# A change to a kernel

A Trainium2 kernel in Tile. Each change is traced through the code before it is run; then its result is given, and at the end why.

## The inputs

From the reference program:

~~~python
D_MODEL = 1024
BATCH = 1
SEQ = 256
DEPTH = 1
D_MIX = D_MODEL
D_LRU = D_MIX // 2
D_ATTN = D_MIX - D_LRU
N_LRU_BLOCKS = 8
LRU_BLOCK = D_LRU // N_LRU_BLOCKS
CONV_WIDTH = 4
LRU_C = 8.0
N_HEADS = 8
HEAD_DIM = D_ATTN // N_HEADS
MOBA_BLOCK = 256
MOBA_TOPK = 3
Q_CHUNK = 32
REL_BUCKETS = 32
REL_MAX_DIST = 128
N_GROUPS = 4
EXPERTS_PER_GROUP = 8
N_EXPERTS = N_GROUPS * EXPERTS_PER_GROUP
EXPERT_TOPK = 2
D_EXPERT = 256
MOE_ROWS = 128
LN_EPS = 1e-5
DEEPNORM_ALPHA = (2.0 * DEPTH) ** 0.25
DEEPNORM_BETA = (8.0 * DEPTH) ** -0.25
N_MOD = 6
D_IN_PROJ = 2 * D_LRU + 3 * D_ATTN
kernel_name = 'hymba_rglru_moba_hmoe_deepnorm_layer'
~~~

The reference program's inputs, by name, type and shape:

~~~text
x: float32 [1, 256, 1024]
c: float32 [1, 1024]
w_ada: float32 [1, 1024, 6144]
b_ada: float32 [1, 6144]
w_in: float32 [1, 1024, 2560]
conv_w: float32 [1, 4, 512]
conv_b: float32 [1, 512]
w_gate_a: float32 [1, 8, 64, 64]
b_gate_a: float32 [1, 8, 64]
w_gate_x: float32 [1, 8, 64, 64]
b_gate_x: float32 [1, 8, 64]
lru_lambda: float32 [1, 512]
rel_bias: float32 [32, 8]
norm_lru_g: float32 [1, 512]
norm_attn_g: float32 [1, 512]
w_out: float32 [1, 1024, 1024]
ln1_g: float32 [1, 1024]
ln1_b: float32 [1, 1024]
w_router_group: float32 [1, 1024, 4]
b_router_group: float32 [1, 4]
w_router_expert: float32 [1, 1024, 32]
b_router_expert: float32 [1, 32]
w1: float32 [1, 32, 1024, 256]
w3: float32 [1, 32, 1024, 256]
w2: float32 [1, 32, 256, 1024]
ln2_g: float32 [1, 1024]
ln2_b: float32 [1, 1024]
~~~

## The kernel

This version passes the check below. Parts that the changes do not touch are left out, as marked.

~~~python
import math
from contextlib import ExitStack
import numpy as np
import concourse.bass as bass
import concourse.tile as tile
from concourse import mybir
from concourse._compat import with_exitstack
F32 = mybir.dt.float32
F32R = mybir.dt.float32r
BF = mybir.dt.bfloat16
I32 = mybir.dt.int32
U32 = mybir.dt.uint32
AF = mybir.ActivationFunctionType
OP = mybir.AluOpType
AX = mybir.AxisListType
PSUM = bass.MemoryType.PSUM
DRAM = bass.MemoryType.DRAM
S, D = 256, 1024
H, DH = 8, 64
NE, DE = 32, 256
KD = D // 128
# ... lines 22 to 30 left out
NU = 1 + U128 + U64 + U32N
class Pack:
    def __init__(self):
        self.cols, self.at, self.n = [], {}, 0
    def put(self, name, a):
        a = np.asarray(a)
        b = np.zeros((128, a.shape[1]), np.float32)
        b[:a.shape[0]] = a
        self.at[name] = (self.n, a.shape[1])
        self.n += a.shape[1]
        self.cols.append(b)
# ... lines 42 to 48 stand in the diff
    bucket = np.where(n < half, n, np.minimum(big, NB - 1))
    oh = np.zeros((NB + 1, 384))
    oh[bucket, np.arange(384)] = rel >= 0
    oh[NB] = rel < 0
    return oh
# ... lines 54 to 60 stand in the diff
    k.put("seg", np.tile(np.concatenate([(e > 0)] * 3), (128, 1)))
    k.put("p", p[:, None])
def pack_inputs(i):
    a = Pack()
    a.put("c", i["c"].reshape(128, KD))
    a.put("ident", np.eye(128))
    a.put("bcol", i["b_ada"].reshape(48, 128).T)
    p = np.arange(128)
    a.put("iota", np.tile(p, (128, 1)))
    a.put("slot", p[:, None] + 128 * np.arange(NU)[None, :])
    a.put("ubase", np.tile(128 * np.arange(NU), (128, 1)))
# ... lines 72 to 77 stand in the diff
    a.put("par", np.concatenate(par, 0).T)
    b = Pack()
    shape_constants(b)
    wr = np.concatenate([i["w_router_expert"][0], i["w_router_group"][0]], 1)
    b.put("wr", wr.reshape(128, -1))
    b.put("br", np.concatenate([i["b_router_expert"], i["b_router_group"]], 1))
    wg = np.zeros((128, 4, 2, 128), np.float32)
    for g, name in ((0, "w_gate_a"), (1, "w_gate_x")):
        w = i[name][0].reshape(4, 2, 64, 64)
        for s in range(2):
            wg[s * 64:(s + 1) * 64, :, g, s * 64:(s + 1) * 64] = w[:, s].transpose(1, 0, 2)
    wg = np.ascontiguousarray(wg.reshape(128, -1))
    ln = np.concatenate([i["ln1_g"], i["ln1_b"], i["ln2_g"], i["ln2_b"]], 0)
    rb = np.concatenate([i["rel_bias"], np.full((1, H), NEG, np.float32)], 0)
    rb = np.ascontiguousarray(np.concatenate([buckets(), rb], 1).astype(np.float32))
    return a, b, wg, rb, np.ascontiguousarray(ln)
PAR = {"cw": 0, "cb": 16, "ba": 20, "bx": 24, "lam": 28, "gl": 32, "ga": 36}
def arrays_of(inputs):
    i = {k: np.asarray(v) for k, v in inputs.items()}
    a, b, wg, rb, ln = pack_inputs(i)
    r = {k: np.ascontiguousarray(i[k]) for k in ("x", "w_ada", "w_in", "w_out", "w1", "w3", "w2")}
    r["b_ada"] = np.ascontiguousarray(i["b_ada"].reshape(12, 512))
    r["pack_a"], r["pack_b"], r["w_gate"], r["rb"], r["ln"] = a.array(), b.array(), wg, rb, ln
    return r, a.at, b.at
@with_exitstack
def layer(ctx: ExitStack, tc: tile.TileContext, at_a, at_b, x, w_ada, b_ada, w_in, w_out, w1, w3, w2,
          pack_a, pack_b, w_gate, rb, ln, out, dbg=None):
    nc = tc.nc
    te, ve, se, ge, sy = nc.tensor, nc.vector, nc.scalar, nc.gpsimd, nc.sync
# ... lines 107 to 110 left out
    cst = ctx.enter_context(tc.tile_pool(name="cst", bufs=1))
# ... lines 112 to 114 left out
    psa = psc.enter_context(tc.tile_pool(name="psa", bufs=1, space=PSUM, reuse_waits="tile"))
    psp = psc.enter_context(tc.tile_pool(name="psp", bufs=3, space=PSUM, reuse_waits="tile"))
    psx_ = ctx.enter_context(ExitStack())
    psx = psx_.enter_context(tc.tile_pool(name="psx", bufs=4, space=PSUM, side="right", reuse_waits="tile"))
    chain = ctx.enter_context(ExitStack())
    tmp = chain.enter_context(tc.tile_pool(name="tmp", bufs=2, side="right", reuse_waits="tile"))
    ch = chain.enter_context(tc.tile_pool(name="ch", bufs=1, side="right", reuse_waits="tile"))
    mox = ctx.enter_context(tc.tile_pool(name="mox", bufs=1))
    front = ctx.enter_context(ExitStack())
    misc = front.enter_context(tc.tile_pool(name="mis", bufs=1, reuse_waits="tile")).tile([128, 4096], F32, name="misc")
    early = ctx.enter_context(ExitStack())
    split_pool = early.enter_context(tc.tile_pool(name="spl", bufs=1, reuse_waits="tile"))
    ul = split_pool.tile([128, 2, KD, 256], F32R, name="ul")
    arena = cst.tile([128, 28672], F32, name="arena")
    X = arena[:, 20480:28672]
    def slot(i):
        return arena[:, i * 4096:(i + 1) * 4096]
    def t4(i):
        return X[:, 4096 + i * 1024:4096 + (i + 1) * 1024].rearrange("p (a b) -> p a b", a=4)
    turn = [0]
    def bank(pool=None):
        turn[0] += 1
        return (pool or (psx, psp)[turn[0] % 2]).tile([128, 512], F32, name="b")
    def abank():
        return psa.tile([128, 512], F32, name="a")
    xt = ch.tile([128, 2, D], F32, name="xt")
# ... lines 141 to 147 stand in the diff
    def K(name, rows=128):
        o, w = at_b[name]
        return pkb[:rows, o:o + w]
    def P(name, m, n=1):
        o = at_a["par"][0] + PAR[name] + m
        return pka[:, o:o + n]
    ada = w_ada[0].rearrange("(p k) n -> p k n", k=KD)
    win = w_in[0].rearrange("(k p) n -> p k n", p=128)
    wov = w_out[0].rearrange("(k p) n -> p k n", p=128)
    def load(s, src):
        n, w = src.shape[1:]
        t = (slot(s) if isinstance(s, int) else s).rearrange("p (k n) -> p k n", k=n)
        for h in range(2):
            q = slice(h * n // 2, (h + 1) * n // 2)
            sy.dma_start(t[:, q], src[:, q])
        return t
    def load_vec(v, q, s):
        return load(s, ada[:, 4 * q:4 * q + 4, v * D:(v + 1) * D])
    def load_ada(g, q, s):
        return load(s, ada[:, 2 * q:2 * q + 2, g * 2048:(g + 1) * 2048])
    def load_win(j, s):
        return load(s, win[:, :, j * 512:(j + 1) * 512])
    def load_wo(j, s):
        return load(s, wov[:, 4 * j:4 * j + 4])
    se.dma_start(pka, pack_a)
    rbt = misc[:NB + 1, 3072:3464]
# ... lines 174 to 176 left out
    AD, W = {}, {}
# ... lines 178 to 183 left out
    ident = A("ident")
    negh = cst.tile([128, 2], F32, name="negh")
    ve.memset(negh, -0.5)
    ones32 = ch.tile([128, 32], F32, name="ones32")
    ve.memset(ones32, 1.0)
# ... lines 189 to 192 left out
    onesf = ch.tile([128, 128], F32, name="onesf")
    ge.memset(onesf, 1.0)
    oneb = ch.tile([128, 128], BF, name="oneb")
    ge.memset(oneb, 1.0)
    def rstd_of(dst, var):
        ve.tensor_scalar(dst, var, EPS, None, op0=OP.add)
        ge.tensor_tensor(dst, dst, negh[:, :dst.shape[1]], op=OP.pow)
    def stats(src):
        st = tmp.tile([128, 2, 6], F32, name="bst")
        mv = tmp.tile([128, 2], F32, name="bmv", bufs=4)
        rs = tmp.tile([128, 1], F32, name="brs", bufs=4)
        for h in range(2):
            ve.bn_stats(st[:, h], src[h] if isinstance(src, (list, tuple)) else src[:, h * 512:(h + 1) * 512])
        ve.bn_aggr(mv, st)
        rstd_of(rs, mv[:, 1:2])
        return mv, rs
    sil = ch.tile([128, KD], F32, name="sil")
    se.activation(sil, A("c"), AF.Tanh, scale=0.5)
    ve.tensor_scalar(sil, sil, 0.5, 0.5, op0=OP.mult, op1=OP.add)
    ve.tensor_mul(sil, sil, A("c"))
# ... lines 213 to 220 stand in the diff
    nx = ch.tile([128, 2, D], F32, name="nx")
    nxT = [bank(psx) for _ in range(4)]
    for i in range(2):
        mv, rs = stats(xt[:, i])
        ve.tensor_scalar(nx[:, i], xt[:, i], mv[:, 0:1], rs, op0=OP.subtract, op1=OP.mult)
        for k in range(KD):
            te.transpose(nxT[k // 2][:, (k % 2) * 256 + i * 128:(k % 2) * 256 + i * 128 + 128],
                         nx[:, i, k * 128:(k + 1) * 128], ident)
    nT = X[:, 6144:8192].rearrange("p (k t) -> p k t", k=KD)
    for b in range(4):
        q = slice(2 * b, 2 * b + 2)
        n = nxT[b].rearrange("p (k t) -> p k t", k=2)
        se.activation(ul[:, 0, q], n, AF.Copy)
        ve.tensor_copy(nT[:, q], n)
        ve.tensor_sub(ul[:, 1, q], n, ul[:, 0, q])
# ... lines 236 to 242 stand in the diff
    lam = P("lam", 0, 4)
    a_, w_, s_, q_, acc_, r_ = [sp[:, i] for i in range(6)]
    ve.tensor_scalar(a_, lam, -1.0, None, op0=OP.mult)
    ve.tensor_tensor(a_, a_, lam, op=OP.max)
    se.activation(w_, a_, AF.Exp, scale=-1.0)
    ge.tensor_scalar(s_, w_, 2.0, None, op0=OP.add)
    ve.reciprocal(s_, s_)
    ge.tensor_mul(s_, s_, w_)
    ge.tensor_mul(q_, s_, s_)
    ge.memset(acc_, 1.0 / 19)
    for n in range(8, -1, -1):
        ge.tensor_mul(acc_, acc_, q_)
        ge.tensor_scalar(acc_, acc_, 1.0 / (2 * n + 1), None, op0=OP.add)
    ge.tensor_mul(acc_, acc_, s_)
    ve.tensor_scalar(r_, lam, -1.0, 0.0, op0=OP.mult, op1=OP.max)
    ge.tensor_scalar(acc_, acc_, 2.0, None, op0=OP.mult)
    ge.tensor_add(r_, r_, acc_)
    cs = ch.tile([128, 2, 4], F32, name="cs")
    ge.tensor_scalar(cs[:, 0], r_, -0.5 * LRU_C, None, op0=OP.mult)
    ge.tensor_scalar(cs[:, 1], r_, 0.5 * LRU_C, None, op0=OP.mult)
    def vec_cols(v):
        pa = abank()
        for k in range(KD):
            for j in range(4):
                te.matmul(pa[32 * j:32 * j + 32, 0:256], cd[:, k], V1[v, k // 4][:, k % 4, j * 256:(j + 1) * 256],
                          start=(k == 0), stop=(k == KD - 1), skip_group_check=True, tile_position=(0, 32 * j))
        r = tmp.tile([128, 256], F32, name="row", bufs=1)
# ... lines 270 to 278 left out
    def rows_of(w, scale=None):
        units.extend((w, k, scale) for k in range(KD))
    def ahead(n):
        while len(split) < min(n, len(units)):
            w, k, scale = units[len(split)]
# ... lines 284 to 287 left out
            else:
                se.activation(t[:, 0], w[:, k], AF.Copy, scale=scale[:, k:k + 1])
                ve.scalar_tensor_tensor(t[:, 1], w[:, k], scale[:, k:k + 1], t[:, 0], op0=OP.mult, op1=OP.subtract)
            split.append(t)
    def half(bs, m):
        return bs[m // 2][:, (m % 2) * 256:(m % 2) * 256 + 256]
    parts3 = ((0, 0), (0, 1), (1, 0))
    def proj_T(u, pool, after=None):
        bs = [bank(pool) for _ in range(2)]
        for k in range(KD):
            ahead(u + k + 4)
            t = split[u + k]
            for m in range(4):
                for a, b in parts3:
                    te.matmul(half(bs, m), t[:, a, m * 128:(m + 1) * 128], ul[:, b, k], start=(k + m % 2 + a + b == 0),
                              stop=(k == KD - 1 and a == 1), skip_group_check=True)
            if after:
                after(k)
        return bs
    rows_of(W["x"], mod1[:, 1])
    px = proj_T(0, psp)
    W["y"] = load_win(1, 0)
    sy.dma_start(pkb, pack_b)
    rows_of(W["y"])
    p = vec_cols(0)
# ... lines 313 to 319 stand in the diff
    ve.tensor_copy(shd, mod1[:, 0, :, None].to_broadcast([128, KD, 32]))
    def u_part(k):
        se.activation(ul[:, 0, k], nT[:, k], AF.Identity, scale=mod1[:, 1, k:k + 1], bias=mod1[:, 0, k:k + 1])
        (ge if k % 2 else ve).tensor_scalar(nT[:, k], nT[:, k], mod1[:, 1, k:k + 1], mod1[:, 0, k:k + 1], op0=OP.mult,
                                            op1=OP.add)
        ve.tensor_sub(ul[:, 1, k], nT[:, k], ul[:, 0, k])
    u_part(0)
    u_part(1)
    pb = bank(psx)
    for k in range(KD):
        j = k % 4
# ... lines 331 to 340 stand in the diff
        se.activation(xl[:, m], half(px, m), AF.Identity, bias=xb[:, m:m + 1])
    def conv(m):
        se.activation(xc[:, m], xl[:, m], AF.Identity, scale=P("cw", 12 + m), bias=P("cb", m))
        for j in range(1, 4):
            ve.scalar_tensor_tensor(xc[:, m, j:], xl[:, m, :S - j], P("cw", (3 - j) * 4 + m), xc[:, m, j:],
                                    op0=OP.mult, op1=OP.add)
    def after_y(k):
        if k < 6:
            u_part(k + 2)
        if k == 0:
            se.activation(rowx, pb, AF.Copy)
        elif k == 2:
            pb2 = bank(psp)
            for j in range(4):
                te.matmul(pb2[:, j:j + 1], rowx[:, j * 128:(j + 1) * 128], inv32, start=True, stop=True)
            ve.tensor_copy(xb, pb2[:, 0:4])
        elif k < 7 and k > 2:
            shift(k - 3)
        if k > 4:
            conv(k - 5)
    rows_of(W["q"])
    py = proj_T(8, psx, after_y)
    W["v"] = load_win(4, 0)
    gy = nx[:, 1].rearrange("p (m t) -> p m t", m=4)
    for b in range(2):
# ... lines 366 to 384 stand in the diff
        eid = ch.tile([128, NS], F32, name="eid")
        for j in range(NS):
            ve.scalar_tensor_tensor(row, rank, float(RS + j), K("e"), op0=OP.is_equal, op1=OP.mult, accum_out=eid[:, j:j + 1])
        ve.tensor_scalar(eos, eid, 128.0, None, op0=OP.mult)
    stat = ch.tile([128, NE], F32, name="stat")
# ... lines 390 to 408 stand in the diff
    av, tv = t4(0), tha
    a2 = t4(1)
    hs = t4(1)
# ... lines 412 to 417 stand in the diff
                for g in range(2):
                    if m % 2 == 0:
                        pg[g].append(bank(psx))
                    te.matmul(half(pg[g], m), wg[:, m, g], xc[:, m], start=True, stop=True)
            for m in range(4):
                se.activation(tha[:, m], half(pg[0], m), AF.Tanh, scale=0.5, bias=hb[:, m:m + 1])
                se.activation(thx[:, m], half(pg[1], m), AF.Tanh, scale=0.5, bias=hb[:, 4 + m:5 + m])
        elif k == 5:
            for m in range(4):
                se.activation(av[:, m], tha[:, m], AF.Exp, scale=cs[:, 0, m:m + 1], bias=cs[:, 0, m:m + 1])
        elif k == 6:
            for m in range(4):
                se.activation(tv[:, m], tha[:, m], AF.Tanh, scale=cs[:, 1, m:m + 1], bias=cs[:, 1, m:m + 1])
# ... lines 431 to 436 stand in the diff
        elif k == 1:
# ... lines 438 to 443 stand in the diff
        elif k == 6:
            ve.tensor_mul(hs, hs, gy)
    qT = nx[:, 0].rearrange("p (m t) -> p m t", m=4)
    kT = nx[:, 1].rearrange("p (m t) -> p m t", m=4)
    pa1 = abank()
    ada_mm(1, 0, pa1)
    AD[1, 2] = load_ada(1, 2, 1)
    rows_of(W["k"])
    pq = proj_T(16, psp, after_q)
# ... lines 453 to 506 stand in the diff
    def v_part(k):
        ahead(32 + k + 4)
        t = split[32 + k]
        for i in range(2):
            for wa, ua in parts3:
# ... lines 512 to 543 stand in the diff
            k = 4 * part + m
            te.matmul(p, mT[:, k, i * 128:(i + 1) * 128], wo[k // 4][:, k % 4, h * 512:(h + 1) * 512],
                      start=(m == 0), stop=(m == 3))
        return p
    def base(i, h):
        p = wo_mm(i, h, 0)
        sl = slice(h * 512, (h + 1) * 512)
        ve.scalar_tensor_tensor(xt[:, i, sl], p, rl[:, i:i + 1], xt[:, i, sl], op0=OP.mult, op1=OP.add)
    mod2p = mox.tile([128, 2, 8], F32, name="mod2p")
    def mod2_cols(o, rows, lo):
        p = bank(psp)
        for h in range(2):
            for k in range(KD):
                te.matmul(p[64 * h:64 * h + 64, k:k + 1], rows[:, k::KD], sel4[:, lo + h:lo + h + 1],
                          start=True, stop=True, skip_group_check=True, tile_position=(0, 64 * h))
        se.activation(mod2p[:, o], p[:, 0:8], AF.Copy, bias=float(o))
    g1b = X[:, 3072:4096]
    for h in range(2):
# ... lines 562 to 584 stand in the diff
    AD[2, 3] = load_ada(2, 3, last)
    merge = ctx.enter_context(ExitStack())
    merge_pool = merge.enter_context(tc.tile_pool(name="mrg", bufs=1, reuse_waits="tile"))
    mT = merge_pool.tile([128, 8, 256], F32, name="mT")
    lnb = merge_pool.tile([128, 2, D], F32, name="lnb")
    for k in range(4):
        ge.tensor_mul(wo[1][:, k], wo[1][:, k], g1b)
    for i in range(2):
        se.activation(xt[:, i], xt[:, i], AF.Copy, scale=ALPHA)
    for m in range(4):
        ve.tensor_scalar(mT[:, m], hs[:, m], P("gl", m), None, op0=OP.mult)
    lnr = t4(2).rearrange("p a b -> p (a b)")
    sy.dma_start(lnr[0:33:32], ln[0:2])
    pa2 = abank()
    ex = {"w1": w1[0].rearrange("e (p k) f -> (e p) (k f)", k=KD), "w3": w3[0].rearrange("e (p k) f -> (e p) (k f)", k=KD),
          "w2": w2[0].rearrange("e (p k) f -> (e p) (k f)", k=2)}
    srows = []
    def load_static(e, part):
        if not srows:
            srows.extend(nc.values_load(eos[0:1, j:j + 1], engines=[mybir.EngineType.SP], min_val=0, max_val=(NE - 1) * 128)
# ... lines 605 to 676 stand in the diff
        for h in range(2):
            ve.bn_stats(st[:, h], src[:, h * 512:(h + 1) * 512])
        return st, mv
    def bn_end(st, mv):
        rs = tmp.tile([128, 1], F32, name="brs", bufs=4)
# ... lines 682 to 693 stand in the diff
        for h in range(2):
            sl = slice(h * 512, (h + 1) * 512)
            ve.scalar_tensor_tensor(xt[:, i, sl], xt[:, i, sl], mv[:, 0:1], lnb[:, 0, sl], op0=OP.subtract, op1=OP.mult)
# ... lines 697 to 722 stand in the diff
        ge.tensor_scalar(nmr[:, i:i + 1], mv[:, 0:1], rs, -1.0, op0=OP.mult, op1=OP.mult)
        se.activation(n2[:, i], x2[:, i], AF.Identity, scale=rs, bias=nmr[:, i:i + 1])
# ... lines 725 to 758 stand in the diff
    ei = ch.tile([128, 2, 8], U32, name="ei")
    mk = ch.tile([128, 2, NE], F32, name="mk")
    om = ch.tile([128, 2, 2, NE], F32, name="om")
    mb = ch.tile([128, 2, NE], BF, name="mb")
    def top(i):
        ve.max(sm[:, i], lg[:, i, NE:40])
        ve.max_index(gi[:, i], sm[:, i], lg[:, i, NE:40])
        ve.tensor_scalar(mk[:, i], K("grp"), gi[:, i, 0:1], NEG, op0=OP.not_equal, op1=OP.mult)
        ve.tensor_add(mk[:, i], mk[:, i], lg[:, i, :NE])
        ve.max(em[:, i], mk[:, i])
        ve.max_index(ei[:, i], em[:, i], mk[:, i])
        for k in range(2):
# ... lines 771 to 777 stand in the diff
    dump("lg", lg)
    p = bank(psp)
    te.matmul(p[:, 64:96], oneb, mb[:, 0], start=True, stop=False)
    te.matmul(p[:, 64:96], oneb, mb[:, 1], start=False, stop=True)
    te.matmul(p[:, 0:32], trib, mb[:, 0], start=True, stop=True)
    te.matmul(p[:, 32:64], oneb, mb[:, 0], start=True, stop=False)
    te.matmul(p[:, 32:64], trib, mb[:, 1], start=False, stop=True)
    ns = ch.tile([128, NE], F32, name="ns")
    r = ch.tile([128, NE], F32, name="r")
    blk = ch.tile([128, 3, NE], F32, name="blk")
    inc = ch.tile([128, 3, NE], F32, name="inc")
    ve.tensor_sub(ns, p[:, 64:96], stat)
    ve.tensor_scalar(r, ns, 192.0, None, op0=OP.is_gt)
    ve.scalar_tensor_tensor(blk[:, 0], ns, 64.0, r, op0=OP.is_gt, op1=OP.add)
    ve.scalar_tensor_tensor(r, blk[:, 0], -128.0, ns, op0=OP.mult, op1=OP.add)
    ve.tensor_scalar(blk[:, 1], r, 32.0, None, op0=OP.is_gt)
    ve.scalar_tensor_tensor(blk[:, 2], r, 0.0, blk[:, 1], op0=OP.is_gt, op1=OP.subtract)
    ve.tensor_tensor_scan(inc.rearrange("p a e -> p (a e)"), K("seg"), blk.rearrange("p a e -> p (a e)"), 0.0,
                          op0=OP.mult, op1=OP.add)
    eidc = ch.tile([128, 4], F32, name="eidc")
    jnk = ch.tile([128, NE], F32, name="jnk")
    for a in range(3):
        ve.scalar_tensor_tensor(jnk, inc[:, a], K("p"), onesf[:, :NE], op0=OP.is_le, op1=OP.mult,
                                accum_out=eidc[:, a:a + 1])
# ... lines 802 to 813 left out
    p2 = bank(psp)
# ... lines 815 to 819 left out
    pl = ch.tile([128, 6, NE], F32, name="pl")
# ... lines 821 to 830 left out
    def fetch(a, ks, at, what="132", sync=False):
        for part, name, lo in (("13", "w1", 0), ("13", "w3", 2048), ("2", "w2", 0)):
            if part in what:
                for k, i in zip(ks, at):
                    to = place[i][part == "2"][:, lo:lo + 2048]
                    with tc.If((sync_n if sync else pool_n)[a] > k):
                        if sync:
                            row = nc.values_load(eoi[0:1, a, k:k + 1], engines=[mybir.EngineType.SP], min_val=0,
# ... lines 839 to 881 left out
    ve.tensor_reduce(sl4, om, axis=AX.X, op=OP.add)
# ... lines 883 to 919 left out
    mo = ctx.enter_context(tc.tile_pool(name="mo", bufs=1, side="right", reuse_waits="tile"))
# ... lines 921 to 926 left out
    lnr = mo.tile([128, 512], F32, name="lnr")
    for i in range(2):
        sy.dma_start(lnr[64 * i:64 * i + 33:32], ln[2 + i:3 + i].rearrange("a (h n) -> (a h) n", h=2))
    pm = ctx.enter_context(tc.tile_pool(name="pm", bufs=4, space=PSUM, reuse_waits="tile"))
    xg.append(mo.tile([128, KD, 256], F32, name="xg1"))
# ... lines 932 to 936 left out
    hh = mo.tile([128, 256], F32, name="hh")
    hT = mo.tile([128, 2, 128], F32, name="hT")
    def combine(h):
        sl = slice(h * 512, (h + 1) * 512)
# ... lines 941 to 943 left out
    def unit(u, ng, at, x, c, then=None, before=True):
# ... lines 945 to 949 left out
        ve.scalar_tensor_tensor(junk, srow, col, wrow, op0=OP.is_equal, op1=OP.mult, accum_out=ws)
# ... lines 951 to 972 left out
        for h in range(2):
            p = mbank()
            sl = slice(h * 512, (h + 1) * 512)
            for j in range(2):
                for g in range(ng):
                    te.matmul(p[g * w:(g + 1) * w], hT[:, j, g * w:(g + 1) * w],
                              place[at[g]][1][:, j * 1024 + h * 512:j * 1024 + (h + 1) * 512], start=(j == 0), stop=(j == 1),
                              skip_group_check=True, tile_position=(0, g * w))
            ys = mo.tile([128, 512], F32, name="ys", bufs=2)
            q = 512 >> h
            for o in range(0, 512, q):
                sl = slice(h * 512 + o, h * 512 + o + q)
                ve.scalar_tensor_tensor(ys[:, o:o + q], p[:, o:o + q], ws, g2b[:, sl], op0=OP.mult, op1=OP.mult)
                se.activation(yh[:, sl], ys[:, o:o + q], AF.Copy)
            for o in range(0, 512, q):
                sl = slice(h * 512 + o, h * 512 + o + q)
# ... lines 989 to 1001 left out
    def first_of_c(at, what="132", sync=True):
# ... lines 1003 to 1055 left out
    tmp = mo
# ... lines 1057 to 1059 left out
    for i, h in ((1, 1), (0, 0), (0, 1), (1, 0)):
        sl = slice(h * 512, (h + 1) * 512)
        mv, rs = ms[i]
# ... lines 1063 to 1084 left out
~~~

## The check

Each version is built for the chip and then run in the instruction-level simulator with its race detector on. The run must end, and the outputs must be finite and agree with the reference within bounds. A version can fail by a data race, a semaphore race, a deadlock, NaN or inf, wrong values, a read of memory that it has not written, or a refusal by the build. The simulator fills memory that was never written with NaN and refuses most reads of bytes that still belong to an earlier tile. Tile gives a tile its slot at its first write; tiles of one tag take their slots in the order in which the code first writes them, while other ready work may be reordered; a deadlock over slots is found when the kernel is built. The race detector takes semaphore waits and drains, with what follows from them, as order. Queue order serves between TensorE's matmuls and transposes, except in the row-tile case below; on another engine it does not order a compute instruction's write after an earlier compute instruction's read, whatever the distance. It also counts as data races, when nothing orders them, two engines on one PSUM bank and 32-partition quadrant, reads included; two matmuls from different row tiles of one tiling mode into one bank and quadrant; and two Pool instructions in which different Q7 cores both read or both write the same 16 partitions, the cores being counted from each operand's start partition. A wait on an engine's compute instruction covers its earlier compute instructions. Most reads of SBUF or PSUM bytes last written under another tensor's name are refused, padding included.

## Change 1, to the kernel above

~~~diff
--- before.py
+++ after.py
@@ -42,7 +42,7 @@
     def array(self):
         return np.ascontiguousarray(np.concatenate(self.cols, 1))
 def buckets():
-    rel = 255 - np.arange(384)
+    rel = np.arange(384) - 127
     n = np.maximum(rel, 0)
     half = NB // 2
     big = half + np.floor(np.log(np.maximum(n, 1) / half) / math.log(MAXD / half) * half + 1e-9).astype(int)
@@ -54,7 +54,6 @@
 def shape_constants(k):
     p = np.arange(128)
     e = np.arange(NE)
-    k.put("flip", np.eye(128)[::-1])
     k.put("before", (p[:, None] < p[None, :]).astype(np.float32))
     k.put("e", np.tile(e, (128, 1)))
     k.put("grp", np.tile(e // 8, (128, 1)))
@@ -72,6 +71,7 @@
     prior = np.stack([i["b_router_expert"][0], np.repeat(i["b_router_group"][0], NE // 4)])
     a.put("prow", np.tile(prior.reshape(1, -1), (128, 1)))
     a.put("pcol", prior.T)
+    a.put("lcol", np.concatenate([i["ln1_g"].reshape(128, KD), i["ln1_b"].reshape(128, KD)], 1))
     par = [i["conv_w"][0].reshape(16, 128), i["conv_b"].reshape(4, 128), i["b_gate_a"].reshape(4, 128),
            i["b_gate_x"].reshape(4, 128), i["lru_lambda"].reshape(4, 128), i["norm_lru_g"].reshape(4, 128),
            i["norm_attn_g"].reshape(4, 128)]
@@ -141,7 +141,7 @@
     pka = cst.tile([128, pack_a.shape[1]], F32, name="pka")
     pkb = ch.tile([128, pack_b.shape[1]], F32, name="pkb")
     wgt = misc[:, 0:1024]
-    b12 = misc[:12, 2560:3072]
+    brows = misc[:, 2048:3072].rearrange("p (g n) -> p g n", g=2)
     def A(name):
         o, w = at_a[name]
         return pka[:, o:o + w]
@@ -213,8 +213,6 @@
     cd = ch.tile([128, KD, 32], F32, name="cd")
     ve.tensor_copy(cd, sil[:, :, None].to_broadcast([128, KD, 32]))
     sel4 = ident[:, 0:128:32]
-    selb = ch.tile([12, 12, 32], F32, name="selb")
-    ve.tensor_copy(selb, ident[:12, :12, None].to_broadcast([12, 12, 32]))
     pv = bank(psp)
     te.matmul(pv[:H, :384], rbt[:, 384:392], rbt[:, 0:384], start=True, stop=True)
     vr = misc[:H, 2048:2432]
@@ -236,7 +234,7 @@
     ve.tensor_copy(vr, pv[:H, :384])
     vrd = drm.tile([H, 384], F32, name="vrd")
     se.dma_start(vrd, vr)
-    Tr = X[:, 2048:4096]
+    T = X[:, 0:2048].rearrange("p (h j) -> p h j", h=H)
     hb = ch.tile([128, 8], F32, name="hb")
     ge.tensor_scalar(hb, P("ba", 0, 8), 0.5, None, op0=OP.mult)
     sp = ch.tile([128, 6, 4], F32, name="sp")
@@ -313,7 +311,8 @@
     ahead(9)
     W["q"] = load_win(2, 3)
     sy.dma_start(wgt, w_gate)
-    sy.dma_start(b12, b_ada)
+    ge.memset(brows[:, 0], 0.0)
+    sy.dma_start(brows[0:128:32, 0], b_ada[4:8])
     AD[1, 0] = load_ada(1, 0, 1)
     ve.tensor_add(mod1[:, 0], p, A("bcol")[:, 0:8])
     shd = misc[:, 3072:3328].rearrange("p (k n) -> p k n", k=KD)
@@ -331,10 +330,9 @@
         te.matmul(pb[32 * j:32 * j + 32], shd[:, k], W["x"][:, k], start=(k < 4), stop=(k >= 4), skip_group_check=True,
                   tile_position=(0, 32 * j))
     W["k"] = load_win(3, 2)
-    sy.dma_start(Tr.rearrange("p (h j) -> p h j", h=H),
-                 bass.AP(tensor=vrd.tensor, offset=vrd.offset, ap=[[1, 128], [384, H], [1, 256]]))
+    sy.dma_start(T, bass.AP(tensor=vrd.tensor, offset=vrd.offset, ap=[[1, 128], [384, H], [1, 256]]))
     AD[1, 1] = load_ada(1, 1, 4)
-    rowx = misc[:, 2048:2560]
+    rowx = brows[:, 1]
     xb = ch.tile([128, 4], F32, name="xb")
     xl, xc = t4(0), t4(1)
     def shift(m):
@@ -366,19 +364,21 @@
         se.activation(gy[:, 2 * b:2 * b + 2].rearrange("p a b -> p (a b)"), py[b], AF.Gelu_apprx_tanh)
     trib = ch.tile([128, 128], BF, name="trib")
     ge.tensor_copy(trib, K("before"))
-    def early_experts():
-        prior = misc[:, 3328:3393]
-        over = misc[:NE, 3456:3520].rearrange("p (a b) -> p a b", a=2)
+    prior = misc[:, 3328:3393]
+    over = misc[:NE, 3456:3520].rearrange("p (a b) -> p a b", a=2)
+    def compare_priors():
         row, col = prior[:, :NE], prior[:NE, 2 * NE:]
         ve.tensor_add(row, A("prow")[:, :NE], A("prow")[:, NE:])
         ve.tensor_add(col, A("pcol")[:NE, 0:1], A("pcol")[:NE, 1:2])
         ve.tensor_scalar(over[:, 0], row[:NE], col, None, op0=OP.is_lt)
         ve.scalar_tensor_tensor(over[:, 1], row[:NE], col, K("before")[:NE, :NE], op0=OP.is_equal, op1=OP.mult)
         ve.tensor_add(over[:, 0], over[:, 0], over[:, 1])
+    def rank_priors():
         p = bank(psx)
         te.matmul(p[:, :NE], onesf[:NE], over[:, 0], start=True, stop=True)
-        rank = prior[:, NE:2 * NE]
-        ve.tensor_copy(rank, p[:, :NE])
+        ve.tensor_copy(prior[:, NE:2 * NE], p[:, :NE])
+    def early_experts():
+        row, rank = prior[:, :NE], prior[:, NE:2 * NE]
         ve.tensor_scalar(stat, rank, RS - 0.5, 32.0, op0=OP.is_gt, op1=OP.mult)
         ve.scalar_tensor_tensor(stat, rank, RS + NS - 0.5, stat, op0=OP.is_lt, op1=OP.mult)
         ve.tensor_scalar(e32, rank, 32.0, -32.0 * RS, op0=OP.mult, op1=OP.add)
@@ -390,19 +390,13 @@
     e32 = ch.tile([128, NE], F32, name="e32")
     eos = ch.tile([128, NS], I32, name="eos")
     def ada_mm(g, q, pt):
-        if q == 0:
-            for j in range(4):
-                te.matmul(pt[32 * j:32 * j + 32], selb[:, 4 * g + j], b12, start=True, stop=False,
-                          skip_group_check=True, tile_position=(0, 32 * j))
         for k in range(2):
             for j in range(4):
                 te.matmul(pt[32 * j:32 * j + 32], cd[:, 2 * q + k], AD[g, q][:, k, j * 512:(j + 1) * 512],
-                          start=False, stop=(q == 3 and k == 1), skip_group_check=True, tile_position=(0, 32 * j))
-    nrow = [0]
-    def ada_rows(pt):
-        r = misc[:, 1024 + 512 * nrow[0]:1536 + 512 * nrow[0]]
-        nrow[0] += 1
-        se.activation(r, pt, AF.Copy)
+                          start=(q == 0 and k == 0), stop=(q == 3 and k == 1), skip_group_check=True, tile_position=(0, 32 * j))
+    def ada_rows(g, pt):
+        r = misc[:, 512 + 512 * g:1024 + 512 * g]
+        ve.tensor_add(r, pt, brows[:, g - 1])
         return r
     wg = wgt.rearrange("p (m g j) -> p m g j", m=4, g=2)
     tha, thx = t4(2), t4(3)
@@ -412,6 +406,8 @@
     def after_q(k):
         if k == 0:
             conv(3)
+        elif k == 1:
+            compare_priors()
         elif k == 3:
             pg = [[], []]
             for m in range(4):
@@ -431,6 +427,7 @@
             ve.scalar_tensor_tensor(thx, thx, 1.0, xc, op0=OP.add, op1=OP.mult)
         elif k == 7:
             ve.tensor_mul(a2, av, av)
+            rank_priors()
     def after_k(k):
         if k == 0:
             ve.scalar_tensor_tensor(a2, a2, 1.0, tv, op0=OP.add, op1=OP.mult)
@@ -438,6 +435,8 @@
             se.activation(a2, a2, AF.Sqrt, scale=0.25)
         elif k == 2:
             ve.tensor_mul(thx, thx, a2)
+        elif k == 3:
+            early_experts()
         elif k == 4:
             for m in range(4):
                 ve.tensor_tensor_scan(hs[:, m], av[:, m], thx[:, m], 0.0, op0=OP.mult, op1=OP.add)
@@ -453,54 +452,75 @@
     AD[1, 3] = load_ada(1, 3, 3)
     for b in range(2):
         se.activation(qT[:, 2 * b:2 * b + 2].rearrange("p a b -> p (a b)"), pq[b], AF.Copy, scale=DH ** -0.5)
-    T = X[:, 0:2048].rearrange("p (h t) -> p h t", h=H)
-    for h in range(4):
-        p = bank(psx)
-        te.matmul(p, K("flip"), Tr[:, h * 512:(h + 1) * 512], start=True, stop=True)
-        se.activation(T[:, 2 * h:2 * h + 2].rearrange("p a b -> p (a b)"), p, AF.Copy)
-    early_experts()
     ada_mm(1, 1, pa1)
     AD[2, 0] = load_ada(2, 0, 4)
     rows_of(W["v"])
+    ge.memset(brows[:, 1], 0.0)
+    sy.dma_start(brows[0:128:32, 1], b_ada[8:12])
     pk = proj_T(24, psp, after_k)
-    wo = [load_wo(0, 2), None]
+    wo = [load_wo(0, 2)]
     ada_mm(1, 2, pa1)
     ada_mm(1, 3, pa1)
-    AD[2, 1] = load_ada(2, 1, 1)
-    AD[2, 2] = load_ada(2, 2, 3)
+    wo.append(load_wo(1, 1))
+    AD[2, 1] = load_ada(2, 1, 3)
     for b in range(2):
-        se.activation(kT[:, 2 * b:2 * b + 2].rearrange("p a b -> p (a b)"), pk[b], AF.Copy)
-    rows1 = ada_rows(pa1)
+        se.activation(kT[:, 2 * b:2 * b + 2], pk[b].rearrange("p (a b) -> p a b", a=2)[:, :, ::-1], AF.Copy)
+    rows1 = ada_rows(1, pa1)
     sqt = t4(0)
     AT = {}
-    def scores(h, pool=None):
-        m, r = h // 2, (h % 2) * 64
+    def scores(i, b, pool=None):
+        n, w = (2, 256) if i else (4, 128)
         p = bank(pool)
-        te.matmul(p[:, 0:256], qT[r:r + 64, m, 128:256], kT[r:r + 64, m], start=True, stop=True)
-        te.matmul(p[:, 256:384], qT[r:r + 64, m, 0:128], kT[r:r + 64, m, 0:128], start=True, stop=True)
-        s = tmp.tile([128, 384], F32, name="s", bufs=3)
-        z = tmp.tile([128, 6], F32, name="z", bufs=4)
-        AT[h] = s, z
-        ve.tensor_tensor(s[:, 0:256], p[:, 0:256], T[:, h], op=OP.add)
-        ve.tensor_tensor(s[:, 256:384], p[:, 256:384], T[:, h, 128:256], op=OP.add)
-        ve.tensor_reduce(z[:, 0:1], s[:, 0:256], axis=AX.X, op=OP.max, negate=True)
-        ve.tensor_reduce(z[:, 1:2], s[:, 256:384], axis=AX.X, op=OP.max, negate=True)
-        se.activation(s[:, 0:256], s[:, 0:256], AF.Exp, bias=z[:, 0:1], accum_out=z[:, 2:3])
-        se.activation(s[:, 256:384], s[:, 256:384], AF.Exp, bias=z[:, 1:2], accum_out=z[:, 3:4])
-    def norm(h):
-        s, z = AT[h]
-        ve.reciprocal(z[:, 4:6], z[:, 2:4])
-        ve.tensor_scalar(s[:, 0:256], s[:, 0:256], z[:, 4:5], None, op0=OP.mult)
-        ve.tensor_scalar(s[:, 256:384], s[:, 256:384], z[:, 5:6], None, op0=OP.mult)
-    def pt(h):
-        s, _ = AT[h]
+        q3 = p.rearrange("p (a b) -> p a b", a=n)
+        for c in range(n):
+            h = n * b + c
+            m, r = h // 2, (h % 2) * 64
+            te.matmul(q3[:, c], qT[r:r + 64, m, i * 128:(i + 1) * 128], kT[r:r + 64, m, 256 - w:256], start=True, stop=True)
+        s = tmp.tile([128, 512], F32, name="s")
+        z = tmp.tile([128, 12], F32, name="z")
+        s3 = s.rearrange("p (a b) -> p a b", a=n)
+        AT[i, b] = s3, z
+        ve.tensor_tensor(s3, q3, T[:, n * b:n * b + n, 0:w], op=OP.add)
+        ve.tensor_reduce(z[:, 0:n], s3, axis=AX.X, op=OP.max, negate=True)
+        for c in range(n):
+            se.activation(s3[:, c], s3[:, c], AF.Exp, bias=z[:, c:c + 1], accum_out=z[:, 4 + c:5 + c])
+    turns = [0]
+    def norm(i, b):
+        s3, z = AT[i, b]
+        n, w = s3.shape[1:]
+        ve.reciprocal(z[:, 8:8 + n], z[:, 4:4 + n])
+        at = turns[0] % 2 * 512
+        turns[0] += 1
+        sn = misc[:, at:at + 512].rearrange("p (a b) -> p a b", a=n)
+        ve.tensor_tensor(sn, s3[:, :, ::-1], z[:, 8:8 + n, None].to_broadcast([128, n, w]), op=OP.mult)
+        AT[i, b] = sn, at
+    def pt(i, b):
+        sn, at = AT[i, b]
+        n, w = sn.shape[1:]
         p = bank()
-        te.transpose(p[:, 0:128], s[:, 256:384], ident)
-        te.transpose(p[:, 128:256], s[:, 0:128], ident)
-        te.transpose(p[:, 256:384], s[:, 128:256], ident)
-        t = tmp.tile([128, 384], F32, name="pT", bufs=2)
-        se.activation(t, p[:, :384], AF.Copy)
-        AT[h] = t
+        for c in range(n):
+            for j in range(w // 128):
+                o = (j * n + c) * 128
+                te.transpose(p[:, o:o + 128], sn[:, c, j * 128:(j + 1) * 128], ident)
+        t = misc[:, 3072 + at:3584 + at]
+        se.activation(t, p, AF.Copy)
+        AT[i, b] = t
+    def pv_mm(i, b):
+        t = AT[i, b]
+        n = 2 if i else 4
+        p = bank()
+        o = i * 128
+        for c in range(n):
+            for j in range(4 // n):
+                h = n * b + c
+                te.matmul(p[c % 2 * 64:c % 2 * 64 + 64, c // 2 * 128:c // 2 * 128 + 128], V[:, j, h * 64:(h + 1) * 64],
+                          t[:, (j * n + c) * 128:(j * n + c) * 128 + 128], start=(j == 0), stop=(j == 4 // n - 1),
+                          skip_group_check=True, tile_position=(0, 64 * (c % 2)))
+        m0 = n * b // 2
+        q = p[:, 0:n * 64].rearrange("p (m t) -> p m t", m=n // 2)
+        se.activation(sqa[:, m0:m0 + n // 2, o:o + 128], q, AF.Square)
+        for m in range(n // 2):
+            ve.tensor_scalar(mT[:, 4 + m0 + m, o:o + 128], q[:, m], P("ga", m0 + m), None, op0=OP.mult)
     V = X[:, 2048:3072].rearrange("p (i d) -> p i d", i=2)
     sqa = t4(3)
     pvv = [bank(psp) for _ in range(2)]
@@ -512,32 +532,20 @@
                 te.matmul(pvv[i], ul[:, ua, k, i * 128:(i + 1) * 128], t[:, wa], start=(k + wa + ua == 0),
                           stop=(k == KD - 1 and wa == 1))
     def rms_rows(sq, pool=None):
+        w = sq.shape[2]
         p = bank(pool)
         for m in range(4):
-            te.matmul(p[32 * m:32 * m + 32, :S], ones32, sq[:, m], start=True, stop=True, skip_group_check=True,
+            te.matmul(p[32 * m:32 * m + 32, :w], ones32, sq[:, m], start=True, stop=True, skip_group_check=True,
                       tile_position=(0, 32 * m))
-        row = tmp.tile([128, S], F32, name="row", bufs=1)
-        se.activation(row, p[:, :S], AF.Copy)
+        row = tmp.tile([128, 256], F32, name="row", bufs=1)[:, :w]
+        se.activation(row, p[:, :w], AF.Copy)
         return row
-    def rms_cols(row, name, pool=None):
+    def rms_cols(row, r, pool=None):
+        n = r.shape[1]
         p2 = bank(pool)
-        for i in range(2):
+        for i in range(n):
             te.matmul(p2[:, i:i + 1], row[:, i * 128:(i + 1) * 128], avg, start=True, stop=True)
-        r = ch.tile([128, 2], F32, name=name)
-        rstd_of(r, p2[:, :2])
-        return r
-    def pv_mm(m):
-        p = bank()
-        for s in range(2):
-            h = 2 * m + s
-            te.matmul(p[s * 64:(s + 1) * 64, 0:256], V[:, 0, h * 64:(h + 1) * 64], AT[h][:, 0:256], start=True,
-                      stop=False, skip_group_check=True, tile_position=(0, 64 * s))
-        for s in range(2):
-            h = 2 * m + s
-            te.matmul(p[s * 64:(s + 1) * 64, 128:256], V[:, 1, h * 64:(h + 1) * 64], AT[h][:, 256:384], start=False,
-                      stop=True, skip_group_check=True, tile_position=(0, 64 * s))
-        se.activation(sqa[:, m], p[:, :S], AF.Square)
-        ve.tensor_scalar(mT[:, 4 + m], p[:, :S], P("ga", m), None, op0=OP.mult)
+        rstd_of(r, p2[:, :n])
     def wo_mm(i, h, part, pool=None):
         p = bank(pool)
         for m in range(4):
@@ -562,23 +570,25 @@
         ge.partition_broadcast(g1b[:, h * 512:(h + 1) * 512], rows1[32 * h:32 * h + 1])
     for k in range(4):
         ge.tensor_mul(wo[0][:, k], wo[0][:, k], g1b)
+    rl = ch.tile([128, 2], F32, name="rl")
+    ra = ch.tile([128, 2], F32, name="ra")
     v_part(0)
     mod2_cols(0, rows1, 2)
     se.activation(sqt, hs, AF.Square)
     v_part(1)
-    scores(0, psx)
+    scores(0, 0, psx)
     v_part(2)
     v_part(3)
     row = rms_rows(sqt, psx)
-    scores(1, psx)
-    norm(0)
+    scores(0, 1, psx)
+    norm(0, 0)
     v_part(4)
-    rl = rms_cols(row, "rl", psx)
+    AD[2, 2] = load_ada(2, 2, 0)
+    rms_cols(row, rl, psx)
     for k in range(5, KD):
         v_part(k)
     for i in range(2):
         se.activation(V[:, i], pvv[i], AF.Copy)
-    wo[1] = load_wo(1, 0)
     early.close()
     late = ctx.enter_context(tc.tile_pool(name="lat", bufs=1, reuse_waits="tile"))
     last = late.tile([128, 4096], F32, name="last")
@@ -605,72 +615,19 @@
                          for j in range(NS))
         src = ex[("w1", "w3", "w2")[part]][bass.ds(srows[e], 128)]
         sy.dma_start(place[e][1] if part == 2 else place[e][0][:, part * 2048:(part + 1) * 2048], src)
-    w2_at = [arena[:, o:o + 2048] for o in (8192, 10240, 0, 2048, 24576, 26624)]
-    place = [(slot(4), w2_at[0]), (slot(1), w2_at[1]), (slot(3), w2_at[2]), (last, w2_at[3])]
+    w2_at = [arena[:, o:o + 2048] for o in (8192, 10240, 4096, 6144, 24576, 26624)]
+    place = [(slot(4), w2_at[0]), (slot(3), w2_at[1]), (slot(0), w2_at[2]), (last, w2_at[3])]
     def statics(*parts):
         for e, part in parts:
             load_static(e, part)
-    scores(2)
-    norm(1)
-    ada_mm(2, 0, pa2)
-    statics((0, 0), (0, 1))
-    pt(0)
-    scores(3)
-    norm(2)
-    ada_mm(2, 1, pa2)
-    statics((1, 0), (1, 1))
-    pt(1)
-    scores(4)
-    norm(3)
-    pv_mm(0)
-    ada_mm(2, 2, pa2)
-    statics((2, 0), (2, 1))
-    pt(2)
-    scores(5)
-    norm(4)
-    base(0, 0)
-    pt(3)
-    scores(6)
-    norm(5)
-    pv_mm(1)
-    base(0, 1)
-    pt(4)
-    scores(7)
-    norm(6)
-    base(1, 0)
-    pt(5)
-    norm(7)
-    pv_mm(2)
-    base(1, 1)
-    statics((0, 2), (1, 2))
-    pt(6)
-    ada_mm(2, 3, pa2)
-    statics((3, 0), (3, 1))
-    rows2 = ada_rows(pa2)
-    for i in range(2):
-        ge.partition_broadcast(lnb[:, i], lnr[32 * i:32 * i + 1])
-    g2b = mox.tile([128, D], F32, name="g2b")
-    for h in range(2):
-        ge.partition_broadcast(g2b[:, h * 512:(h + 1) * 512], rows2[64 + 32 * h:65 + 32 * h])
-    pt(7)
-    pv_mm(3)
     wr = K("wr").rearrange("p (k e) -> p k e", k=KD)
     wsh = t4(1).rearrange("p a b -> p (a b)")[:, 0:KD * 72].rearrange("p (k e) -> p k e", k=KD)
     x2, n2 = xt, nx
     lg = ch.tile([128, 2, 40], F32, name="lg")
     ve.memset(lg, NEG)
-    crow = ch.tile([128, 72], F32, name="crow")
+    crow = ch.tile([128, 144], F32, name="crow")
     aid = ch.tile([128, 128], F32, name="aid")
     ve.tensor_scalar(aid, ident, ALPHA, None, op0=OP.mult)
-    bss = [[wo_mm(0, 0, 1, psx)], []]
-    row = rms_rows(sqa, psp)
-    mod2_cols(1, rows2, 0)
-    ra = rms_cols(row, "ra", psp)
-    bss[0].append(wo_mm(0, 1, 1, psx))
-    bss[1].append(wo_mm(1, 0, 1, psx))
-    bss[1].append(wo_mm(1, 1, 1, psx))
-    load_static(2, 2)
-    load_static(3, 2)
     def bn(i, src):
         st = tmp.tile([128, 2, 6], F32, name="bst")
         mv = tmp.tile([128, 2], F32, name="bmv", bufs=4)
@@ -682,12 +639,12 @@
         ve.bn_aggr(mv, st)
         rstd_of(rs, mv[:, 1:2])
         return mv, rs
-    def z_of(i):
+    def z_of(i, bs):
         st = tmp.tile([128, 2, 6], F32, name="bst")
         mv = tmp.tile([128, 2], F32, name="bmv", bufs=4)
         for h in range(2):
             sl = slice(h * 512, (h + 1) * 512)
-            ve.scalar_tensor_tensor(xt[:, i, sl], bss[i][h], ra[:, i:i + 1], xt[:, i, sl], op0=OP.mult, op1=OP.add)
+            ve.scalar_tensor_tensor(xt[:, i, sl], bs[h], ra[:, i:i + 1], xt[:, i, sl], op0=OP.mult, op1=OP.add)
             ve.bn_stats(st[:, h], xt[:, i, sl])
         return bn_end(st, mv)
     def x2_of(i, mv, rs):
@@ -697,26 +654,101 @@
         for h in range(2):
             sl = slice(h * 512, (h + 1) * 512)
             ve.scalar_tensor_tensor(xt[:, i, sl], xt[:, i, sl], rs, lnb[:, 1, sl], op0=OP.mult, op1=OP.add)
-    def x2_T(i, fill=None):
-        x2T = t4(3 * i).rearrange("p a b -> p (a b)").rearrange("p (k t) -> p k t", k=KD)
+    def raw_T(i):
+        zT = t4(3 * i).rearrange("p a b -> p (a b)").rearrange("p (k t) -> p k t", k=KD)
         for b in range(2):
             p = bank(psp)
             for k in range(4):
-                te.transpose(p[:, k * 128:(k + 1) * 128], x2[:, i, 4 * b + k::KD], ident)
-            se.activation(x2T[:, 4 * b:4 * b + 4], p.rearrange("p (a t) -> p a t", a=4), AF.Copy)
-        if fill:
-            fill()
+                te.transpose(p[:, k * 128:(k + 1) * 128], xt[:, i, 4 * b + k::KD], ident)
+            se.activation(zT[:, 4 * b:4 * b + 4], p.rearrange("p (a t) -> p a t", a=4), AF.Copy)
+        return zT
+    def raw_mm(i, zT):
         p = bank(psp)
         for k in range(KD):
-            te.matmul(p[:, 0:36], x2T[:, k], wsh[:, k, 0:36], start=(k == 0), stop=(k == KD - 1))
+            te.matmul(p[:, 0:36], zT[:, k], wsh[:, k, 0:36], start=(k == 0), stop=(k == KD - 1))
         return p
-    def logits(i, pl, st):
+    def raw_end(i, p, st):
         mv, rs = st
-        t = tmp.tile([128, 36], F32, name="lgt")
-        ve.scalar_tensor_tensor(t, crow[:, 0:36], mv[:, 0:1], pl[:, :36], op0=OP.mult, op1=OP.add)
-        ve.scalar_tensor_tensor(lg[:, i, 0:36], t, rs, crow[:, 36:72], op0=OP.mult, op1=OP.add)
-    merge.close()
-    nhl = ctx.enter_context(tc.tile_pool(name="nhp", bufs=1, reuse_waits="tile")).tile([128, 2, 2, D], F32R, name="nhl")
+        t = tmp.tile([128, 36], F32, name="lgr")
+        ve.scalar_tensor_tensor(t, crow[:, 0:36], mv[:, 0:1], p[:, :36], op0=OP.mult, op1=OP.add)
+        ve.scalar_tensor_tensor(t, t, rs, crow[:, 72:108], op0=OP.mult, op1=OP.add)
+        return t
+    def logits(i, t, st):
+        mv, rs = st
+        ve.scalar_tensor_tensor(t, crow[:, 36:72], mv[:, 0:1], t, op0=OP.mult, op1=OP.add)
+        ve.scalar_tensor_tensor(lg[:, i, 0:36], t, rs, crow[:, 108:144], op0=OP.mult, op1=OP.add)
+    def constants():
+        ve.tensor_tensor(wsh[:, :, 36:72], wr, mod2p[:, 1, :, None].to_broadcast([128, KD, 36]), op=OP.mult)
+        ve.tensor_tensor(wsh[:, :, 0:36], wsh[:, :, 36:72], A("lcol")[:, 0:8, None].to_broadcast([128, KD, 36]), op=OP.mult)
+        p = abank()
+        for k in range(KD):
+            te.matmul(p[:, 0:72], onesf, wsh[:, k], start=(k == 0), stop=(k == KD - 1), skip_group_check=True)
+        for k in range(KD):
+            te.matmul(p[:, 72:108], A("lcol")[:, 8 + k:9 + k].to_broadcast([128, 128]), wsh[:, k, 36:72],
+                      start=False, stop=False, skip_group_check=True)
+            te.matmul(p[:, 108:144], mod2p[:, 0, k:k + 1].to_broadcast([128, 128]), wr[:, k],
+                      start=False, stop=False, skip_group_check=True)
+        te.matmul(p[:, 108:144], onesf[0:1], K("br", 1), start=False, stop=True, skip_group_check=True)
+        se.activation(crow[:, 0:72], p[:, 0:72], AF.Copy, scale=-1.0)
+        se.activation(crow[:, 72:144], p[:, 72:144], AF.Copy)
+    scores(1, 0)
+    norm(0, 1)
+    pt(0, 0)
+    ada_mm(2, 0, pa2)
+    statics((0, 0), (0, 1))
+    pv_mm(0, 0)
+    pt(0, 1)
+    scores(1, 1)
+    norm(1, 0)
+    ada_mm(2, 1, pa2)
+    statics((1, 0), (1, 1))
+    pv_mm(0, 1)
+    row = rms_rows(sqa[:, :, 0:128])
+    pt(1, 0)
+    base(0, 0)
+    rms_cols(row, ra[:, 0:1])
+    base(0, 1)
+    pv_mm(1, 0)
+    bs = [wo_mm(0, h, 1, psx) for h in range(2)]
+    scores(1, 2, psp)
+    norm(1, 1)
+    lnst = [z_of(0, bs)]
+    ada_mm(2, 2, pa2)
+    statics((2, 0), (2, 1))
+    pt(1, 1)
+    zT0 = raw_T(0)
+    for i in range(2):
+        ge.partition_broadcast(lnb[:, i], lnr[32 * i:32 * i + 1])
+    scores(1, 3)
+    norm(1, 2)
+    ada_mm(2, 3, pa2)
+    statics((3, 0), (3, 1))
+    rows2 = ada_rows(2, pa2)
+    g2b = mox.tile([128, D], F32, name="g2b")
+    for h in range(2):
+        ge.partition_broadcast(g2b[:, h * 512:(h + 1) * 512], rows2[64 + 32 * h:65 + 32 * h])
+    pv_mm(1, 1)
+    base(1, 0)
+    x2_of(0, *lnst[0])
+    pt(1, 2)
+    mod2_cols(1, rows2, 0)
+    base(1, 1)
+    statics((0, 2), (1, 2))
+    norm(1, 3)
+    pv_mm(1, 2)
+    pt(1, 3)
+    constants()
+    pv_mm(1, 3)
+    st0 = bn_end(*bn(0, x2[:, 0]))
+    bs = [wo_mm(1, 0, 1, psx)]
+    row = rms_rows(sqa[:, :, 128:256], psp)
+    pl0 = raw_mm(0, zT0)
+    rms_cols(row, ra[:, 1:2], psp)
+    bs.append(wo_mm(1, 1, 1, psx))
+    statics((2, 2), (3, 2))
+    t0 = raw_end(0, pl0, lnst[0])
+    logits(0, t0, st0)
+    lnst.append(z_of(1, bs))
     place += [(misc, w2_at[4]), (X[:, 0:4096], w2_at[5])]
     nmr = ch.tile([128, 2], F32, name="nmr")
     def parts(i, mv, rs):
@@ -725,34 +757,23 @@
         se.activation(nhl[:, 0, i], n2[:, i], AF.Copy)
     def low_part(i):
         ge.tensor_sub(nhl[:, 1, i], n2[:, i], nhl[:, 0, i])
-    x2_of(0, *z_of(0))
-    for o in (1, 0):
-        ve.tensor_tensor(wsh[:, :, 36 * (1 - o):36 * (1 - o) + 36], wr, mod2p[:, o, :, None].to_broadcast([128, KD, 36]),
-                         op=OP.mult)
-    st0 = bn_end(*bn(0, x2[:, 0]))
-    lnst = z_of(1)
     psx_.close()
     accp = ctx.enter_context(tc.tile_pool(name="accp", bufs=1, space=PSUM, side="right", reuse_waits="tile"))
     acc = [[accp.tile([128, 512], F32, name=f"acc{i}{h}") for h in range(2)] for i in range(2)]
     def acc_init(i):
         for h in range(2):
             te.matmul(acc[i][h], aid, x2[:, i, h * 512:(h + 1) * 512], start=True, stop=False, skip_group_check=True)
-    def constants():
-        p = abank()
-        for k in range(KD):
-            te.matmul(p[:, 0:72], onesf, wsh[:, k], start=(k == 0), stop=False, skip_group_check=True)
-        te.matmul(p[:, 36:72], onesf[0:1], K("br", 1), start=False, stop=True, skip_group_check=True)
-        se.activation(crow[:, 0:36], p[:, 0:36], AF.Copy, scale=-1.0)
-        se.activation(crow[:, 36:72], p[:, 36:72], AF.Copy)
-        acc_init(0)
-    pl0 = x2_T(0, constants)
+    zT1 = raw_T(1)
+    pl1 = raw_mm(1, zT1)
+    acc_init(0)
+    x2_of(1, *lnst[1])
+    st1 = bn(1, x2[:, 1])
+    t1 = raw_end(1, pl1, lnst[1])
+    merge.close()
+    nhl = ctx.enter_context(tc.tile_pool(name="nhp", bufs=1, reuse_waits="tile")).tile([128, 2, 2, D], F32R, name="nhl")
     parts(0, *st0)
     low_part(0)
-    x2_of(1, *lnst)
-    st1 = bn(1, x2[:, 1])
-    pl1 = x2_T(1)
     st1 = bn_end(*st1)
-    logits(0, pl0, st0)
     sm = ch.tile([128, 2, 8], F32, name="sm")
     em = ch.tile([128, 2, 8], F32, name="em")
     gi = ch.tile([128, 2, 8], U32, name="gi")
@@ -771,7 +792,7 @@
             ve.tensor_scalar(om[:, k, i], K("e"), ei[:, i, k:k + 1], None, op0=OP.is_equal)
         ve.tensor_add(mb[:, i], om[:, 0, i], om[:, 1, i])
     top(0)
-    logits(1, pl1, st1)
+    logits(1, t1, st1)
     top(1)
     parts(1, *st1)
     low_part(1)
~~~

### Trace

1. The hunks, in order.
- `buckets`: `rel` now runs `n - 127`. `flip` is removed and `lcol` (128×16) is added to `pka`.
- `b12` becomes `brows = misc[:, 2048:3072]`. `selb` is removed. `Tr` is dropped and `T = X[:, 0:2048]` is loaded straight from `vrd`.
- `brows[:, 0]` gets a memset and a DMA of `b_ada[4:8]`. `rowx` moves to `brows[:, 1]`.
- `early_experts` is split in three, called from `after_q` and `after_k`.
- `ada_mm` gets `start` at q=0, k=0. `ada_rows` adds the bias on VectorE.
- The flip matmuls are removed. The `wo` and `AD[2, ·]` slots change, and `kT` is copied reversed.
- New `scores(i, b)`, `norm`, `pt`, `pv_mm` handle several heads per PSUM bank and use `misc` as scratch.
- `rms_rows` and `rms_cols` take widths. `rl` and `ra` are allocated earlier.
- `w2_at` and `place` change slots.
- The tail is rescheduled with `raw_T`, `raw_mm`, `raw_end` and a new `constants`. `nhl` is allocated later.

2. Does the bias table agree with the reversed keys? `T[p, h, j] = vrd[h, p + j]`, so `rel = p + j - 127`. Column c of `kT` holds key `255 - c`.
- i=1: query 128+p, column j is key 255−j, and the distance is p+j−127.
- i=0: the slice `256 - w:256` is 128:256, so column j is key 127−j and the distance is again p+j−127, with `T[..., 0:128]`.
- The largest index is 127+255 = 382, below 384.
- `norm` reads `s3[:, :, ::-1]`, which puts key j at column j of `sn` for both widths.

The index arithmetic agrees.

3. Are the `brows` bytes written before they are read?
- `brows[:, 0]` is `misc[:, 2048:2560]`, which overlaps `vr = misc[:H, 2048:2432]`. The memset follows `se.dma_start(vrd, vr)` in code on the same tile `misc`, so Tile orders it behind that read.
- The DMA fills partitions 0, 32, 64 and 96. These are the only rows consumed later, by `rows1[32 * h:32 * h + 1]` and `sel4`. The other rows are 0 from the memset.
- `rowx = brows[:, 1]` is 2560:3072. It is written at `after_y(0)` and read at `after_y(2)`. The memset and the DMA of `b_ada[8:12]` come after those, and before `ada_rows(2, pa2)`.
- `r` is 1024:1536 for g=1 and 1536:2048 for g=2, the same addresses as before.

4. Is the accumulation in `ada_mm` right? At q=0, k=0 the four j matmuls each carry `start=True` and write quadrant j of `pa1`. The Trainium skill, PSUM — Partial Sum Buffer, states that a first matmul clears the written-bits of the bank only on the quadrants it writes. So j=1 leaves the bits of j=0 set, and the later k and q trips add.

5. Slot turnover.
- Slot 1 holds `AD[1, 2]`, which `ada_mm(1, 2)` reads before `load_wo(1, 1)`.
- Slot 3 holds `AD[1, 3]`, then `AD[2, 1]`, then static expert 1 after `ada_mm(2, 1)`.
- Slot 0 receives `AD[2, 2]` after `v_part(4)`. That call runs `ahead(40)`, after which all 8 units 32..39 of `W["v"]` are split, so slot 0 has been fully read by then.
- `w2_at[0:2]` is slot 2 (`wo[0]`), loaded after `base(1, 1)`.
- `w2_at[2:4]` is slot 1 (`wo[1]`), loaded after `wo_mm(1, 1, 1)`.

Each overwrite follows the last reader in code.

6. The priors. `prior` is 3328:3393 and `over` is 3456:3520. The new `pt` scratch 3072:4096 overlaps both, but its first write is `pt(0, 0)`, long after `early_experts` at `after_k(3)`. `rank_priors` takes one `psx` bank at `after_q(7)` and frees it with one copy.

7. The new `scores` matmuls, first call `scores(0, 0, psx)`. Here n=4, w=128, and there is one bank `p = bank(pool)`.
- c=0: h=0, m=0, r=0. Operands are on partitions 0:64, output `q3[:, 0]` = columns 0:128, all 128 partitions.
- c=1: h=1, m=0, r=64. Operands are on partitions 64:128, output columns 128:256 of the same bank, all 128 partitions.
- c=2: r=0, columns 256:384. c=3: r=64, columns 384:512.

The Trainium skill, TensorE: Matmul & The Clock Gate, states that the row tile follows the start partition of `lhsT` and `rhs`, and that matmuls in distinct row groups run concurrently. So c=0 is row tile 0 and c=1 is row tile 64. Both have K=64 and M=128, the same tiling mode, and both write all four quadrants of one bank.

8. Is there any order between c=0 and c=1? They are consecutive `te.matmul` calls in the loop with no instruction between them. Their outputs are disjoint columns and their inputs are only read. Tile gives two TensorE instructions on one bank queue order only. The check does not accept queue order across row tiles, and it names this pair as a data race. The Trainium skill, PSUM — Partial Sum Buffer, reports that such writes collide on the chip and that software must synchronise them. The old `scores(h)` took a fresh bank per head and used a single r for both matmuls; that separation is what the change removes. The same pair recurs for i=1: `scores(1, b)` has h=2b at r=0 and h=2b+1 at r=64 in one bank. All six calls carry the race, whatever the schedule.

9. Does anything fail earlier, at the build?
- `tmp` tags `s` and `z` now have the pool's 2 slots. The code order is `scores(0,0)`, `scores(0,1)`, `norm(0,0)`, `scores(1,0)`, `norm(0,1)`, `scores(1,1)`, `norm(1,0)`, `scores(1,2)`, `norm(1,1)`, `scores(1,3)`. Each third tile is first written after the `norm` that frees the first, so there is no cycle over these slots.
- `s` shrinks from 3×1536 to 2×2048 bytes, the `pT` tag and `selb` are removed, and `crow` grows by 288 bytes.
- PSUM: during `v_part`, `pvv` holds 2 of 3 `psp` banks and `mod2_cols` uses the third. In the tail, `bs` holds 2 of 4 `psx` banks until `z_of`. `constants` takes the single `psa` slot after `ada_rows(2, pa2)` has read `pa2`.
- The reversed PSUM read on ScalarE and the zero-step stationary operands in `constants` are new; the Trainium skill does not say whether they are refused.

10. The remaining places.
- `pv_mm(0, b)`: all four matmuls have `start=True` and K=128. c=2 clears the bits of c=0's quadrants, but nothing accumulates there afterwards. For i=1, each c runs j=0,1 on its own quadrants.
- `norm` and `pt` alternate `at` = 0, 512. Each `sn` is read by `pt` before the second-next `norm`, and each `t` by `pv_mm` before its reuse.
- `constants`: columns 72:144 have clear bits after k=0's `start`, so the first write overwrites and the rest add.
- `raw_T(0)` writes `t4(0)`, after `rms_rows(sqt)`. `raw_T(1)` writes `t4(3)`, after the last `sqa` read.
- The logits algebra applies both layer norms through `crow` in the order `raw_end`, then `logits`, with matching columns.

11. Weighing. The build shows no certain refusal; the two new operand forms in step 9 remain a small possibility. The layout, slot and accumulation changes close. The fault of steps 7 and 8 is certain on every schedule and is met at `scores(0, 0, psx)`, before any of the rescheduled tail runs. The forecast is a data race between row-tile matmuls in one PSUM bank.

Verdict before the run: it fails with a data race (chance of passing: 6 in 100).

### Result

The version failed with a data race.

~~~text
PsumBankConflict: PSUM bank conflict (core 0): PE WRITE(b_1033) and the earlier PE WRITE(b_1033) both use PSUM bank 7, partitions 0-31, and nothing orders them: the earlier instruction is PE instruction #551 and engine PE is only synchronized with PE instructions through #522. PSUM collision: two Tensor Engine matmuls from different row tiles (stationary operands at SBUF partitions 0 and 64, tiling mode 64x128) write the same PSUM bank quadrant (partitions 0-127 and 0-127) without ordering. The PE array runs different row tiles of one tiling mode concurrently; on trn2 this is NRT error 1004 (PSUM_COLLISION) at 4 or more fp32 columns per matmul and silently wrong sums at 1-2 columns.
Prior Instruction I-1034 :  PE Matmult out=[dt.float32@b_1033_set:[[512, 128], [1, 128]]] in=[dt.float32@nx_126_set+1152:[[2048, 64], [1, 128]], dt.float32@nx_126_set:[[2048, 64], [1, 128]]] start_tensor_calc=True stop_tensor_calc=True tile_size=(64, 128) tile_position=(0, 0) 
Current Instruction I-1035 :  PE Matmult out=[dt.float32@b_1033_set+128:[[512, 128], [1, 128]]] in=[dt.float32@nx_126_set+132224:[[2048, 64], [1, 128]], dt.float32@nx_126_set+131072:[[2048, 64], [1, 128]]] start_tensor_calc=True stop_tensor_calc=True tile_size=(64, 128) tile_position=(64, 0) 
~~~

## Trying a fix

Steps 7 and 8 found this. b_1033 is the bank of scores(0, 0, psx): I-1034 is c=0 at row position 0, columns 0:128, and I-1035 is c=1 at 64, columns 128:256. PE is synchronized only through #522, not #551. One bank per head parity separates them.

~~~diff
--- before.py
+++ after.py
@@ -471,15 +471,16 @@
     def scores(i, b, pool=None):
         n, w = (2, 256) if i else (4, 128)
-        p = bank(pool)
-        q3 = p.rearrange("p (a b) -> p a b", a=n)
-        for c in range(n):
-            h = n * b + c
-            m, r = h // 2, (h % 2) * 64
-            te.matmul(q3[:, c], qT[r:r + 64, m, i * 128:(i + 1) * 128], kT[r:r + 64, m, 256 - w:256], start=True, stop=True)
         s = tmp.tile([128, 512], F32, name="s")
         z = tmp.tile([128, 12], F32, name="z")
         s3 = s.rearrange("p (a b) -> p a b", a=n)
         AT[i, b] = s3, z
-        ve.tensor_tensor(s3, q3, T[:, n * b:n * b + n, 0:w], op=OP.add)
+        for g in range(2):
+            r = 64 * g
+            p = bank(pool)
+            q3 = p[:, 0:256].rearrange("p (a b) -> p a b", a=n // 2)
+            for c in range(g, n, 2):
+                m = (n * b + c) // 2
+                te.matmul(q3[:, c // 2], qT[r:r + 64, m, i * 128:(i + 1) * 128], kT[r:r + 64, m, 256 - w:256], start=True, stop=True)
+            ve.tensor_tensor(s3[:, g:n:2], q3, T[:, n * b + g:n * b + n:2, 0:w], op=OP.add)
         ve.tensor_reduce(z[:, 0:n], s3, axis=AX.X, op=OP.max, negate=True)
         for c in range(n):
~~~

Each bank now receives matmuls from one row tile only: two heads of 128 columns or one of 256. s3 keeps its head order, so norm, pt and pv_mm stand. Each call takes two banks in turn, each freed by its own add, which shifts the psx and psp alternation without closing a cycle. The remaining risk is a hidden fault, chiefly the reversed reads, the broadcast stationary operands or the rescheduled tail. Chance of passing: 72 in 100.

The patched version passed the check.

The pass confirms the cure: each score bank now takes matmuls from one row tile, in all six calls. The run was on the simulator, not on a chip. The order of the heads is kept. What is given up is the packing of a whole bank: each call now fills half of two banks and makes two adds instead of one. The listing shows no other place to mend.

## Why change 1 failed

The rule that decides the case comes from the race detector's message and the Trainium skill, PSUM — Partial Sum Buffer, which agree: different row tiles of one tiling mode must not write one bank and quadrant unsynchronised, and queue order does not serve. Before the change, `scores(h)` used one `r` per bank. A chip would likely be harmed too (not run): these matmuls write at least 128 columns, and the skill reports error 1004 from 4 columns up.

The trace in hindsight. Steps 7 and 8 decided it, and both hold.

The failing run already settled the doubt of step 9 about the build: the reversed PSUM read and the zero-step stationary operands in `constants` were not refused, and no cycle over slots arose. The pass of the patched version adds that both forms ran in the simulator and that the outputs stayed within bounds. It settles nothing about them on the chip.

Step 5 rested on left-out lines for slot 0 holding `W["v"]` being split in `ahead`, and for the first loads of the slots; step 9's pool sums were partial. The trace named no second fault, and the patched version showed none.

To carry over. When a change packs several matmuls with K below 128 into one PSUM bank, list the start partition of each matmul's operands. Those of one tiling mode that start in different row tiles and write a common quadrant need separate banks, or a wait or an explicit drain between them, even with disjoint columns.
